# A change to a kernel

A Trainium2 kernel in raw Bass. Each change is traced through the code before it is run; then its result is given, and at the end why.

## The inputs

From the reference program:

~~~python
D_MODEL = 1024
BATCH = 1
SEQ = 4096
DEPTH = 1
HEAD_DIM = 64
ROT_DIM = HEAD_DIM // 4
ROPE_THETA = 500000.0
BLOCK = 128
N_MEM = 256
D_MIX = D_MODEL
C_HEADS = 4
C_W = C_HEADS * HEAD_DIM
A_Q_HEADS = (D_MIX - C_W) // (2 * HEAD_DIM)
A_KV_HEADS = 2
A_GROUP = A_Q_HEADS // A_KV_HEADS
A_W = A_Q_HEADS * HEAD_DIM
A_KV_W = A_KV_HEADS * HEAD_DIM
A_WINDOW = 128
B_HEADS = A_Q_HEADS
B_W = B_HEADS * HEAD_DIM
B_CONFIGS = ((128, 1), (512, 4), (2048, 16))
RMS_EPS = 1e-6
IN_WIDTHS = (A_W, A_KV_W, A_KV_W, A_W,
             B_W, B_W, B_W, B_W,
             C_W, C_W)
D_IN = sum(IN_WIDTHS)
IN_SPLITS = tuple(int(s) for s in np.cumsum(IN_WIDTHS)[:-1])
kernel_name = "hybrid_swa_sink_dilated_memxattn_layer"
_drawn_inputs = setup_inputs
def setup_inputs(seed: int = 0) -> dict:
    key = jax.random.key(seed)
    ks = jax.random.split(key, 10)
    f32 = jnp.float32
    x = jax.random.normal(ks[0], (BATCH, SEQ, D_MODEL), f32)
    mem = jax.random.normal(ks[1], (BATCH, N_MEM, D_MODEL), f32)
    pre_norm = 1.0 + 0.02 * jax.random.normal(ks[2], (DEPTH, D_MODEL), f32)
    w_in = jax.random.normal(ks[3], (DEPTH, D_MODEL, D_IN), f32) * D_MODEL ** -0.5
    sink_a = 0.5 * jax.random.normal(ks[4], (DEPTH, A_Q_HEADS), f32)
    mem_norm = 1.0 + 0.02 * jax.random.normal(ks[5], (DEPTH, D_MODEL), f32)
    w_mem_kv = jax.random.normal(ks[6], (DEPTH, D_MODEL, 2 * C_W), f32) * D_MODEL ** -0.5
    w_out = jax.random.normal(ks[7], (DEPTH, D_MIX, D_MODEL), f32) * D_MIX ** -0.5
    post_norm = 1.0 + 0.02 * jax.random.normal(ks[8], (DEPTH, D_MODEL), f32)
    return {"x": x, "mem": mem, "pre_norm": pre_norm, "w_in": w_in,
            "sink_a": sink_a, "mem_norm": mem_norm, "w_mem_kv": w_mem_kv,
            "w_out": w_out, "post_norm": post_norm}
def setup_inputs(seed=0):
    import zlib
    import numpy as np
    out = dict(_drawn_inputs(seed))
    spreads = {}
    factors = {'sink_a': 8.0, 'mem_norm': 5.989, 'post_norm': 4.222}
    for name, (base, spread) in spreads.items():
        noise = np.random.default_rng([zlib.crc32(name.encode()), seed]).standard_normal(out[name].shape)
        drawn = base * np.exp(spread * noise) if base else spread * noise
        out[name] = __import__('jax').numpy.asarray(drawn.astype(out[name].dtype))
    for name, factor in factors.items():
        out[name] = (out[name] * factor).astype(out[name].dtype)
    return out
~~~

## The kernel

This version passes the check below. Parts that the changes do not touch are left out, as marked.

~~~python
from collections import namedtuple
from contextlib import ExitStack
import concourse.bass as bass
from concourse import mybir
F32 = mybir.dt.float32
F32R = mybir.dt.float32r
ALU = mybir.AluOpType
ACT = mybir.ActivationFunctionType
P = 128
D = 1024
KD = D // P
SEQ = 4096
NMEM = 256
HD = 64
CHUNK = 512
HALF = SEQ // 2
NCH = HALF // CHUNK
NC = NCH // 2
SCALE = HD ** -0.5
# ... lines 20 to 36 left out
def project_stage(nc, io, sc, early):
    with ExitStack() as ctx:
        sb = lambda n, s, d=F32: ctx.enter_context(nc.sbuf_tensor("p_" + n, s, d))
        sem = lambda n: ctx.enter_context(nc.semaphore("p_" + n))
        QT = SEQ // 4
        NCH = QT // CHUNK
# ... lines 43 to 96 left out
        NR, NQ, NV, NG = len(ROPE_TILES), NQK, len(V_TILES), len(GATE_TILES)
# ... lines 98 to 120 left out
        with nc.Block() as block:
            @block.sync
            def _(sp):
# ... lines 124 to 152 left out
                for quarter in range(4):
# ... lines 154 to 159 left out
                    def store_qk(i, b, last):
                        next_w(i, b)
                        for c in range(NCH):
                            sp.wait_ge(out_ready, C0 + i * NCH + c + 1)
                            at = (quarter * NCH + c) * CHUNK
# ... lines 165 to 167 left out
                    def store_v(i, b, last):
                        next_w(i, b)
                        for c in range(NCH):
                            sp.wait_ge(out_ready, C0 + i * NCH + c + 1)
                            at = (quarter * NCH + c) * CHUNK
# ... lines 173 to 184 left out
                    def store_g(i, b, last):
                        next_w(i, b)
                        for c in range(NCH):
                            sp.wait_ge(out_ready, C0 + i * NCH + c + 1)
                            at = (quarter * NCH + c) * CHUNK
# ... lines 190 to 399 left out
            def _(pe):
# ... lines 401 to 410 left out
                for t in range(XT):
                    turn(0, t, t % 2)
                    if t == XT - 3:
                        pe.wait_ge(m_scaled, MT)
                        for k in range(KD):
                            for m in range(MT):
                                at = (k % 2) * NMEM + m * P
# ... lines 418 to 499 left out
def spread_queries(nc, q, copied):
    by = q[:, 0, :].rearrange("p (r a) -> p r a", a=P)
    for r in range(4):
        nc.gpsimd.tensor_copy(q[:, 1, r * CHUNK:(r + 1) * CHUNK].rearrange("p (b i a) -> p b i a", i=4, a=8),
                              by[:, 4 * r:4 * r + 4, :].rearrange("p i (b a) -> p b i a", a=8)).then_inc(copied, 1)
    natural_queries(nc, q, 2, copied)
def natural_queries(nc, q, place, copied):
    by = q[:, 0, :].rearrange("p (r a) -> p r a", a=P)
    nc.gpsimd.tensor_copy(q[:, place, :].rearrange("p (b r a) -> p b r a", r=16, a=8),
                          by.rearrange("p r (b a) -> p b r a", a=8)).then_inc(copied, 1)
def by_residue(k):
    return k.rearrange("p (r a) -> p r a", r=16)
def named(**things):
    return namedtuple("Named", list(things))(**things)
class Unit:
    def __init__(self, kind, q, k, keys, tiles, out, column):
        self.kind = kind
# ... lines 517 to 523 left out
        tiles = [("v4", m // NCH, (m % NCH) * 4 + r) for m in (n - 1, n) if m >= 0]
# ... lines 525 to 529 left out
        tiles = [("v1", m // 16, m % 16) for m in (n - 1, n) if m >= 0]
# ... lines 531 to 542 left out
def queries_of(q, u, s):
    place, at = {"r16": lambda: (0, u.q), "r4": lambda: (1, 4 * u.q[1] + u.q[0]),
                 "r1": lambda: (2 if s is None else 1 + s, u.q), "mem": lambda: (1 + (s or 0), u.q)}[u.kind]()
    return q[:, place, at * P:(at + 1) * P]
def keys_of(k, u):
    if u.kind == "mem":
        return k[:, u.k:u.k + u.keys]
    by = by_residue(k)
# ... lines 551 to 556 left out
def place_of(bank, u):
    if u.kind in ("r16", "mem"):
        return bank[:, u.out * P:(u.out + 1) * P]
    by = bank.rearrange("p (r a) -> p r a", a=32)
    if u.kind == "r4":
        return by[:, 4 * u.out:4 * u.out + 4, :].rearrange("p i (b a) -> p b i a", a=8)
# ... lines 563 to 568 stand in the diff
    FLAT = [[u for g in plan for u in g] for plan in PLANS]
    NU = len(FLAT[0])
# ... lines 571 to 579 stand in the diff
    first_of = {}
    bank_of = []
    at = 0
    for g, group in enumerate(PLANS[0]):
        first_of[at] = g
        bank_of += [g] * len(group)
        at += len(group)
        last_of[at // 2 - 1] = g
    MERGED = NG - NC
    def ge(eng, sem, value):
        if not isinstance(value, int) or value > 0:
# ... lines 591 to 606 stand in the diff
    q_copied = buf.early.q_copied if kind == "B" else sem("q_copied") if kind == "A" else None
    k_loaded = [sem(f"k_loaded{s}") for s in range(2)]
    early_heads = 0 if prev else 1
    v_loaded = [sem(f"v_loaded{s}") for s in range(2)]
    gate_loaded = [sem(f"y_free_gate_loaded{b}") for b in range(2)]
    y_stored = [sem(f"y_stored{b}") for b in range(2)]
    mask_loaded = sem("mask_loaded") if prev else None
    scores_ready, max_ready, sums_ready = sem("scores_ready"), sem("max_ready"), sem("sums_ready")
    weighted, turned, turned_copied = sem("weighted"), sem("turned"), sem("turned_copied")
    values_done = sem("values_done")
    kept = sem("kept")
    bank_read, y_ready = sem("bank_read"), sem("y_ready")
    coef_ready = sem("coef_ready")
# ... lines 620 to 626 stand in the diff
            return rows[:, g * HALF // 2:(g + 1) * HALF // 2]
        return rows.rearrange("p (r a) -> p r a", a=P)[:, :, g * HD:(g + 1) * HD]
    def halves_of(place):
# ... lines 630 to 666 stand in the diff
            cols = slice(0, n) if kind == "C" else to
            hi, lo, row = {"A": (sc["qk_hi"], sc["qk_lo"], KA + (h // 3) * HD),
                           "B": (sc["qk_hi"], sc["qk_lo"], KB + h * HD),
                           "C": (sc["mk_hi"], sc["mk_lo"], h * HD)}[kind]
            for part, place in ((hi, k_hi), (lo, k_lo)):
                for half in range(2):
                    dst, src = place[half * HD:(half + 1) * HD, :], part[bass.ds(row, HD), cols]
                    if kind == "C":
                        dst = dst[:, to]
                    else:
# ... lines 677 to 698 stand in the diff
        def load_mask():
            if kind == "A":
                sp.wait_ge(prev.max_ready, prev.TOTAL - prev.NP + 8)
# ... lines 702 to 756 stand in the diff
            n = number(phase) * NP + slot
            if slot == 0:
                p = number(phase)
                if kind == "C":
                    pe.wait_ge(q_loaded[s], 32 * h + 32)
                elif kind == "A":
                    pe.wait_ge(q_copied, p + 1)
                elif isinstance(p, int) and p == 0:
                    pe.wait_ge(buf.early.q_loaded, 32)
                else:
                    pe.wait_ge(q_loaded, 32 * p)
                if early_heads and isinstance(h, int) and h == 0:
# ... lines 769 to 776 stand in the diff
                if slot == 3 and prev.kind == "B":
                    pe.wait_ge(prev.coef_ready, prev.phases)
            ge(pe, max_ready, n - NS + 1)
            for j in range(2):
                u = FLAT[s][2 * slot + j]
                out = ps_s[:, slot % NS, j, 2 * P - u.keys:]
                w = queries_of(q, u, None if kind == "B" else s)
                nc.tensor.matmul(out, w, keys_of(k_hi[:, 0:NKEY], u), start=True, stop=False)
                last = nc.tensor.matmul(out, w, keys_of(k_lo[:, 0:NKEY], u), start=False, stop=True)
# ... lines 786 to 806 stand in the diff
            h, s = phase
            p = number(phase)
            if e == 0:
                pe.wait_ge(v_loaded[s], 16 * (3 if kind == "B" else 1) * ((h // 3 if kind == "A" else h) + 1))
            pe.wait_ge(turned_copied, p * NP + e + 1)
            bank = bank_of[2 * e]
            first = 2 * e in first_of
            if first:
                if 2 <= bank < MERGED + 2 and MERGED:
                    pe.wait_ge(kept, p * MERGED + bank - 1)
                else:
                    before = p * NC + (bank - MERGED - 2 if bank >= 2 else bank - 2)
                    if prev and isinstance(before, int) and before < 0:
                        pe.wait_ge(prev.bank_read, prev.phases * NC + before + 1)
# ... lines 821 to 832 left out
            last.then_inc(values_done, 1)
        def turn(phase, e):
            h, s = phase
            p = number(phase)
            pe.wait_ge(weighted, p * NP + e + 1)
            if prev and isinstance(p, int) and p == 0 and e < 2:
                pe.wait_ge(prev.turned_copied, prev.TOTAL + e - 1)
# ... lines 840 to 846 left out
        return named(scores=scores, exchange=exchange, turn=turn, times_values=times_values)
    def vector_parts(dve):
# ... lines 849 to 852 left out
        def scores(phase, slot):
            h, s = phase
            p = number(phase)
            n = p * NP + slot
            dve.wait_ge(scores_ready, n + 1)
            if prev and isinstance(h, int) and h == 0:
                dve.wait_ge(prev.turned, prev.TOTAL - (1 - s) * prev.NP - NP + slot + 1)
                if slot == 0:
                    dve.wait_ge(mask_loaded, 16)
            ge(dve, turned, n + 1 - 2 * NP)
            if kind == "A" and slot == 0:
                dve.nop(nofuse=True)
                nc.vector.tensor_copy(sink_now[:, s, :], sink[:, :, bass.ds(h, 1)].rearrange(
                    "p a o -> p (a o)")).then_inc(sink_ready, 1)
                dve.wait_ge(sink_ready, p + 1)
            dve.nop(nofuse=True)
            for j in range(2):
                u = FLAT[s][2 * slot + j]
                a = 2 * P - u.keys
                start = sink_now[:, s, 1:2] if kind == "A" else 3e38
                last = nc.vector.tensor_tensor_reduce(
                    out=probs[:, s, 2 * slot + j, a:], in0=ps_s[:, slot % NS, j, a:], in1=masks[u.kind][:, a:],
                    scale=-SCALE, scalar=start, op0=ALU.add, op1=ALU.min,
                    accum_out=stat[:, s, 0, u.column:u.column + 1])
            last.then_inc(max_ready, 1)
        def inverse(phase, slot):
            p, s = number(phase), phase[1]
            if slot == 1:
                dve.wait_ge(sums_ready, p * NP + NP)
                if kind == "A":
                    dve.wait_ge(exps_ready, p + 1)
                    nc.vector.tensor_tensor(work[:, 1, :], work[:, 0, :], stat[:, s, 1, :],
                                            ALU.add).then_inc(step, 1)
                    dve.wait_ge(step, p + 1)
                    nc.vector.reciprocal(coef[:, s, :], work[:, 1, :]).then_inc(coef_ready, 1)
                else:
# ... lines 889 to 914 stand in the diff
                nc.vector.tensor_tensor(work[:, 2, 0:32].rearrange("p (a n) -> p a n", a=2),
                                        low.unsqueeze(1).broadcast_to([P, 2, 16]), x[:, :, 0, :], ALU.subtract)
                nc.vector.tensor_tensor(work[:, 2, 32:48], low, m1, ALU.subtract).then_inc(shifted, 1)
            if slot == 5:
# ... lines 919 to 925 left out
                own(nc.vector.reciprocal(work[:, 6, 0:16], work[:, 5, 0:16]))
                inv = work[:, 6, 0:16]
                nc.vector.tensor_tensor(coef[:, s, 32:48], ex[:, 32:48], inv, ALU.mult)
                nc.vector.tensor_tensor(work[:, 7, 0:32].rearrange("p (a n) -> p a n", a=2),
# ... lines 930 to 944 stand in the diff
            if e == 0:
                dve.wait_ge(coef_ready, p + 1 + C1)
            for j in range(2):
                u = FLAT[s][2 * e + j]
# ... lines 949 to 951 left out
        def finish(phase, d):
            if last_of.get(d, -1) >= MERGED:
                finish_bank(phase, d, last_of[d] - MERGED)
        def finish_bank(phase, d, c):
# ... lines 956 to 958 left out
            dve.wait_ge(values_done, p * NP + d + 1)
            dve.wait_ge(gate_loaded[s], 32 * h + 32)
            bank = ps_o[:, (MERGED + c) % 2, :]
            if kind == "C":
                by = gate[:, s, c * CHUNK:(c + 1) * CHUNK]
            else:
                by = gate[:, s, :].rearrange("p (r a) -> p r a", a=HD)[:, :, 32 * c:32 * c + 32]
                bank = bank.rearrange("p (u r a) -> p u r a", u=4, a=32)
                by = by.rearrange("p (u r) a -> p u r a", u=4)
            if kind == "B":
                dve.wait_ge(kept, p * MERGED + MERGED)
                ge(dve, y_ready, n)
                far = y16.rearrange("p (u r) a -> p u r a", u=2)
                whole = summed.rearrange("p u (r a) -> p u r a", a=32)
                for g in range(2):
                    rows = slice(g * HD, (g + 1) * HD)
                    for of in range(2):
                        last = nc.vector.tensor_tensor(
# ... lines 977 to 987 stand in the diff
            p = number(phase)
            act.wait_ge(max_ready, p * NP + slot + 1)
            for j in range(2):
                u = FLAT[s][2 * slot + j]
                place = probs[:, s, 2 * slot + j, 2 * P - u.keys:]
                last = nc.scalar.activation(place, place, ACT.Exp, scale=-1.0,
                                            bias=stat[:, s, 0, u.column:u.column + 1],
                                            accum_out=stat[:, s, 1, u.column:u.column + 1])
            last.then_inc(sums_ready, 1)
        def exchange(phase, slot):
            p, s = number(phase), phase[1]
            if kind == "A" and slot == 0:
                act.wait_ge(max_ready, p * NP + NP)
                nc.scalar.activation(work[:, 0, :], stat[:, s, 0, :], ACT.Exp,
                                     bias=sink_now[:, s, 0:1]).then_inc(exps_ready, 1)
            if kind == "B" and slot == 4:
                act.wait_ge(shifted, 2 * p + 1)
                nc.scalar.activation(work[:, 3, :], work[:, 2, :], ACT.Exp).then_inc(exps_ready, 1)
        def copy(phase, e):
            h, s = phase
            p = number(phase)
            act.wait_ge(turned, p * NP + e + 1)
            if prev and isinstance(p, int) and p == 0 and e < 4:
                act.wait_ge(prev.values_done, prev.TOTAL + e - 3)
            ge(act, values_done, p * NP + e - 3)
            a = [2 * P - FLAT[s][2 * e + j].keys for j in range(2)]
            if a[0] == a[1]:
                nc.scalar.activation(pT[:, e % 4, :, a[0]:], ps_t[:, e % 2, :, a[0]:],
                                     ACT.Copy).then_inc(turned_copied, 1)
            else:
                nc.scalar.activation(pT[:, e % 4, 0, a[0]:], ps_t[:, e % 2, 0, a[0]:], ACT.Copy)
                nc.scalar.activation(pT[:, e % 4, 1, a[1]:], ps_t[:, e % 2, 1, a[1]:],
                                     ACT.Copy).then_inc(turned_copied, 1)
        def keep(phase, d):
            if not 0 <= last_of.get(d, -1) < MERGED:
                return
            p, g = number(phase), last_of[d]
            act.wait_ge(values_done, p * NP + d + 1)
# ... lines 1026 to 1032 stand in the diff
        for g in range(2):
            pool.dma_start(stored_half(sc["y"], h, s, g),
# ... lines 1035 to 1055 stand in the diff
            if prev:
                prev.store(pool, prev.heads - 1, s)
        with pool.Fori(1, heads) as h:
            for s in range(2):
                copy_queries(pool, h, s)
                store(pool, h - 1, s)
    return named(
# ... lines 1063 to 1069 stand in the diff
    for k in range(0, KD, 4):
        sp.dma_start(ahead.yT[:, b, k:k + 4, :], sc["y"][k * P:(k + 4) * P, bass.ts(i, n)].rearrange(
            "(k p) n -> p k n", p=P)).then_inc(ahead.y_loaded[b], 16)
def attend_stage(nc, io, sc, early, probs, ahead):
    with ExitStack() as ctx:
        sb = lambda n, shape, d=F32: ctx.enter_context(nc.sbuf_tensor("a_" + n, shape, d))
        NU = B_UNITS
        for n, size in (("q_place", 3 * HALF), ("k_hi_place", SEQ), ("k_lo_place", SEQ)):
            sb(n, [P, size], F32R)
        buf = named(
            early=early,
            q=early.q,
            k_hi=early.k_hi, k_lo=early.k_lo,
            v={n: sb(n, [P, 2, 16, HD]) for n in ("v16", "v4", "v1")},
            gate=sb("gate", [P, 2, HALF // 2]),
            probs=probs,
            pT=sb("pT", [P, 4, 2, 2 * P]),
            stat=sb("stat", [P, 2, 2, NU]),
            coef=sb("coef", [P, 2, NU]),
            masks={kind: sb("mask" + kind, [P, 2 * P]) for kind in MASKS},
            ident=sb("ident", [P, P]),
# ... lines 1091 to 1098 stand in the diff
        consts = ctx.enter_context(nc.semaphore("a_consts"))
        CONSTS = 16 * (3 + len(MASKS))
        groups = []
        for kind in "BAC":
# ... lines 1103 to 1109 stand in the diff
            n = lag + c.g.NP - keep
            def pair(i):
# ... lines 1112 to 1121 stand in the diff
                for v in slot.new:
                    a.parts.scores(a.phase, v)
                if slot.pair:
                    x, e = slot.pair
                    x.parts.turn(x.phase, e)
                if c:
                    c.parts.exchange(c.phase, i)
                if slot.before and slot.before[1] % 2:
                    for x, e in (slot.two_before, slot.before):
# ... lines 1131 to 1146 stand in the diff
                    x, e = slot.pair
                    x.parts.copy(x.phase, e)
                if slot.two_before:
                    x, e = slot.two_before
# ... lines 1151 to 1156 stand in the diff
            c = b = None
            for g in groups:
                parts = parts_of(g)
                at = lambda h, s: named(g=g, parts=parts, phase=(h, s))
                for s in range(2):
# ... lines 1162 to 1169 left out
        with nc.Block() as block:
            @block.sync
            def _(sp):
                sp.dma_start(buf.ident[:], io["ident"]).then_inc(consts, 16)
                sp.dma_start(buf.sel[:], io["sel"]).then_inc(consts, 16)
                sp.dma_start(buf.sink[:, 0, :], io["sink"].broadcast_to([P, 6])).then_inc(consts, 16)
                for kind in MASKS:
                    sp.dma_start(buf.masks[kind][:], io["mask" + kind]).then_inc(consts, 16)
                for g in groups:
                    g.loads(sp)
                sp.dma_start(ahead.gain, io["post_gain"].broadcast_to([P, D])).then_inc(ahead.gain_loaded, 16)
                for b in range(2):
                    sp.dma_start(ahead.xb[:, b, :], io["x"][b * P:(b + 1) * P, :]).then_inc(ahead.x_loaded[b], 16)
                for g in groups[:-1]:
                    for b in range(2):
                        sp.wait_ge(g.y_stored[b], 32 * g.heads)
                sp.wait_ge(groups[-1].y_stored[0], 32 * groups[-1].heads)
# ... lines 1187 to 1213 left out
def finish_stage(nc, io, sc, out, ahead):
    with ExitStack() as ctx:
        sb = lambda n, s, d=F32: ctx.enter_context(nc.sbuf_tensor("f_" + n, s, d))
        sem = lambda n: ctx.enter_context(nc.semaphore("f_" + n))
# ... lines 1218 to 1233 left out
        with nc.Block() as block:
            @block.sync
            def _(sp):
                def load_x(i, b):
                    sp.dma_start(xb[:, b, :], io["x"][bass.ts(i, P), :]).then_inc(x_loaded[b], 16)
                def store(i, b):
# ... lines 1240 to 1325 left out
            def _(pe):
                def product(i, b):
                    pe.wait_ge(y_lo_ready, i + 1)
                    for t in range(2):
                        if not isinstance(i, int) or i >= 2:
                            pe.wait_ge(normed, 2 * i + t - 3)
                        first = isinstance(i, int) and i == 0 and t == 0
# ... lines 1333 to 1346 left out
def build(nc, io, out):
# ... lines 1348 to 1354 left out
    with ExitStack() as ctx:
        sem = lambda n: ctx.enter_context(nc.semaphore("e_" + n))
        with ExitStack() as places:
            places.enter_context(nc.sbuf_tensor("e_probs", [P, 2, B_UNITS, 2 * P], F32))
            q = places.enter_context(nc.sbuf_tensor("q", [P, 3, HALF], F32R))
            k_hi, k_lo = (places.enter_context(nc.sbuf_tensor(n, [P, SEQ], F32R)) for n in ("k_hi", "k_lo"))
        early = named(q=q, k_hi=k_hi, k_lo=k_lo, q_loaded=sem("q_loaded"), q_copied=sem("q_copied"), k_loaded=[sem(f"k_loaded{s}") for s in range(2)])
        project_stage(nc, io, sc, early)
        sem = lambda n: ctx.enter_context(nc.semaphore("f_" + n))
        probs = ctx.enter_context(nc.sbuf_tensor("probs", [P, 2, B_UNITS, 2 * P], F32))
        room = probs[:, :, 0:2 * B_UNITS // 3, :].rearrange("p s u n -> p s (u n)")
        ahead = named(
# ... lines 1367 to 1380 left out
def constants():
# ... lines 1382 to 1391 left out
    at16 = p
    at4q, at4k = 4 * (8 * (p // 32) + p % 8) + p // 8 % 4, 4 * (p % 32) + p // 32
    at1 = 16 * (p % 8) + residue(p // 8)
    def mask(q, k, inclusive):
        q, k = q[:, None], k[None, :]
# ... lines 1397 to 1403 stand in the diff
            "sel": sel, "ident": np.eye(P, dtype=np.float32)}
def kernel(x, mem, pre_norm, w_in, sink_a, mem_norm, w_mem_kv, w_out, post_norm):
    import numpy as np
    import concourse.bacc as bacc
    from concourse.bass_utils import run_bass_kernel_spmd
# ... lines 1409 to 1422 left out
~~~

## The check

Each version is built for the chip and then run in the instruction-level simulator with its race detector on. The run must end, and the outputs must be finite and agree with the reference within bounds. A version can fail by a data race, a semaphore race, a deadlock, NaN or inf, wrong values, a read of memory that it has not written, or a refusal by the build. The simulator fills memory that was never written with NaN and refuses most reads of bytes that still belong to an earlier tile.

## Change 1, to the kernel above

~~~diff
--- before.py
+++ after.py
@@ -563,6 +563,8 @@
     return by[:, :, 8 * u.out:8 * u.out + 8]
 def head_group(nc, io, sc, kind, buf, ctx, prev):
     heads = {"A": 6, "B": 6, "C": 4}[kind]
+    Q_SLOTS = {1: 0, 2: 1, 3: 2, 4: 3, 6: 4, 7: 5, 9: 6, 10: 7}
+    Q_ORDER = {8: 1, 9: 2, 10: 3, 11: 4, 12: 6, 20: 8}
     q_row = {"A": QA, "B": QB, "C": QC}[kind]
     y_row = {"A": 0, "B": 384, "C": 768}[kind]
     PLANS = [units_of(kind, s) for s in range(2)]
@@ -571,9 +573,9 @@
     NP = NU // 2
     NG = len(PLANS[0])
     EARLY = 13 if kind == "B" else 1
-    COPIES = {"B": 5, "A": 1, "C": 0}[kind]
+    COPIES = {"B": 8, "A": 1, "C": 0}[kind]
     NS = 3 if kind == "B" else 4
-    TAIL = 8 if kind == "B" else 2
+    TAIL = 12 if kind == "B" else 4
     NKEY = 2 * NMEM if kind == "C" else SEQ
     kinds_v = {"A": ["v1"], "B": ["v16", "v4", "v1"], "C": ["v1"]}[kind]
     last_of = {}
@@ -591,16 +593,18 @@
             eng.wait_ge(sem, value)
     sem = lambda n: ctx.enter_context(nc.semaphore(kind + "_" + n))
     q, k_hi, k_lo, v, pT, ident = buf.q, buf.k_hi, buf.k_lo, buf.v, buf.pT, buf.ident
+    if kind == "C":
+        k_hi, k_lo = (buf.v["v4"][:, i, :, :].rearrange("p t n -> p (t n)")[:, 0:2 * NMEM].bitcast(F32R) for i in range(2))
+        v = {"v1": v["v16"]}
     probs, stat, coef, work = (buf.probs[:, :, B_UNITS - NU:, :], buf.stat[:, :, :, 0:NU], buf.coef[:, :, 0:NU],
                                buf.work[:, :, 0:NU])
     sink, sink_now, sel, moved = buf.sink, buf.sink_now, buf.sel, buf.moved
     masks = {"A": {"r1": buf.masks["B16"]}, "C": {"mem": buf.masks["B4"]},
              "B": {"r16": buf.masks["B16"], "r4": buf.masks["B4"], "r1": buf.masks["B1"]}}[kind]
-    gate = buf.gate
+    gate, picked = buf.gate, buf.picked
     y16, summed = buf.probs[:, 0, 0:8, 0:P], buf.probs[:, 0, 8:12, 0:P]
-    sel16, sel4 = sel[:, 0:8], sel[:, 8:40]
-    col16, col4 = sel[:, 40:56], sel[:, 56:60]
-    moved_back = moved[:, :, :, :].rearrange("p a b n -> p (a b) n")
+    sel16, col16, col4 = sel[:, 0:8], sel[:, 8:24], sel[:, 24:28]
+    group4 = sel[:, 28:].rearrange("p (b n) -> p b n", n=P)
     ps_s, ps_t, ps_o, ps_x = buf.ps_s, buf.ps_t, buf.ps_o, buf.ps_s[:, 3, :, :].rearrange("p a n -> p (a n)")
     sink_ready = sem("sink_ready") if kind == "A" else None
     q_loaded = [sem(f"q_loaded{s}") for s in range(2)] if kind == "C" else sem("q_loaded")
@@ -620,7 +624,7 @@
     spread, gathered, shifted, exps_ready = sem("spread"), sem("gathered"), sem("shifted"), sem("exps_ready")
     step, spread_back, gathered_back = sem("step"), sem("spread_back"), sem("gathered_back")
     done_sem = y_ready if kind == "B" else bank_read
-    DVE_STEPS = 5 if kind == "B" else 1
+    DVE_STEPS = 8 if kind == "B" else 1
     def stored_half(of, h, s, g):
         rows = of[bass.ds(y_row + h * HD, HD), s * HALF:(s + 1) * HALF]
         if kind == "C":
@@ -630,37 +634,42 @@
         return place if kind == "C" else place.rearrange("p (r a) -> p r a", a=HD)
     def number(phase):
         return phase[0] * 2 + phase[1]
+    def copied_by(p):
+        return COPIES * p - 3 if kind == "B" else p
     TOTAL = 2 * heads * NP
     def loads(sp):
-        def first_head(h):
-            return isinstance(h, int) and h == 0
         def load_q(h, s):
             rows = bass.ds(q_row + h * HD, HD)
             cols = slice(s * HALF, (s + 1) * HALF)
             n = h * 2 + s
-            if not prev and isinstance(n, int) and n == 0:
+            if not prev and n == 0:
                 return
             if kind == "C":
-                if isinstance(n, int) and n < 2:
+                if n < 2:
                     sp.wait_ge(prev.scores_ready, prev.TOTAL - (1 - s) * prev.NP)
                 else:
                     sp.wait_ge(scores_ready, (n - 1) * NP)
                 place, done = 1 + s, q_loaded[s]
             else:
-                if isinstance(n, int) and n == 0:
+                if n == 0:
                     sp.wait_ge(prev.scores_ready, prev.TOTAL - prev.NP + 8)
-                    sp.wait_ge(prev.q_copied, prev.phases * prev.COPIES)
+                    sp.wait_ge(prev.q_copied, prev.copied_by(prev.phases))
                 else:
                     if kind == "B":
                         sp.wait_ge(scores_ready, (n - 1) * NP + 8)
-                        sp.nop(nofuse=True)
-                    sp.wait_ge(q_copied, n * COPIES)
+                    sp.wait_ge(q_copied, copied_by(n))
                 place, done = 0, q_loaded
-            sp.nop(nofuse=True)
             sp.dma_start(q[0:HD, place, :].bitcast(F32), sc["qk_hi"][rows, cols]).then_inc(done, 16)
             sp.dma_start(q[HD:P, place, :].bitcast(F32), sc["qk_lo"][rows, cols]).then_inc(done, 16)
         def load_k(h, s):
-            if not prev and first_head(h):
+            if kind == "C":
+                if h > 0:
+                    sp.wait_ge(scores_ready, (2 * h + s - 1) * NP)
+            elif h > 0:
+                sp.wait_ge(scores_ready, (2 * h - 1) * NP + (NP if s else EARLY))
+            elif prev:
+                sp.wait_ge(prev.scores_ready, prev.TOTAL - prev.NP + (prev.NP if s else prev.EARLY))
+            else:
                 return
             n = NKEY // 2
             to = slice(s * n, (s + 1) * n)
@@ -677,22 +686,25 @@
                         dst, src = by_residue(dst)[:, :, s * P:(s + 1) * P], src.rearrange("p (r a) -> p r a", a=P)
                     sp.dma_start(dst.bitcast(F32), src).then_inc(k_loaded[s], 16)
         def load_v(h, s):
-            sp.nop(nofuse=True)
             if kind == "C":
+                if h > 0:
+                    sp.wait_ge(values_done, (2 * h + s - 1) * NP)
                 sp.dma_start(v["v1"][:, s, 0:2, :], sc["mv"][:, bass.ts(h, HD)].rearrange(
                     "(t p) n -> p t n", p=P)).then_inc(v_loaded[s], 16)
                 return
+            if h > 0:
+                sp.wait_ge(values_done, (2 * h - 1) * NP + (NP if s else EARLY))
+            elif prev:
+                sp.wait_ge(prev.values_done, prev.TOTAL - prev.NP + (prev.NP if s else prev.EARLY))
             col = (h // 3) * HD if kind == "A" else P + h * HD
             for n in kinds_v:
                 rows = sc[n][s * HALF:(s + 1) * HALF, bass.ds(col, HD)]
                 sp.dma_start(v[n][:, s, :, :], rows.rearrange("(t p) n -> p t n", p=P)).then_inc(v_loaded[s], 16)
         def load_gate(h, s):
-            p = h * 2 + s
-            if not isinstance(h, int) or h > 0:
+            if h > 0:
                 sp.wait_ge(y_stored[s], 32 * h)
             elif prev:
                 sp.wait_ge(prev.y_stored[s], 32 * prev.heads)
-            sp.nop(nofuse=True)
             for g in range(2):
                 sp.dma_start(halves_of(gate[g * HD:(g + 1) * HD, s, :]),
                              stored_half(sc["gate"], h, s, g)).then_inc(gate_loaded[s], 16)
@@ -702,55 +714,30 @@
                 sp.dma_start(buf.masks["B16"][:], io["maskA"]).then_inc(mask_loaded, 16)
             else:
                 sp.dma_start(buf.masks["B4"][:], io["maskC"]).then_inc(mask_loaded, 16)
-        def head(h, first, new_keys=True):
-            p0, p1 = (h - 1) * 2, (h - 1) * 2 + 1
-            def scored(phase, n_pairs, n_before):
-                if not first:
-                    sp.wait_ge(scores_ready, phase * NP + n_pairs)
-                    sp.nop(nofuse=True)
-                elif prev:
-                    sp.wait_ge(prev.scores_ready, n_before)
-            def valued(phase, n_pairs, n_before):
-                if not first:
-                    sp.wait_ge(values_done, phase * NP + n_pairs)
-                elif prev:
-                    sp.wait_ge(prev.values_done, n_before)
-            total = prev.TOTAL if prev else 0
-            early = total - prev.NP + prev.EARLY if prev else 0
-            early_of = (p0, NP) if kind == "C" else (p1, EARLY)
-            load_q(h, 0)
-            if not first:
-                load_gate(h - 1, 1)
-            if new_keys:
-                scored(*early_of, total if kind == "C" else early)
-                load_k(h, 0)
-            if first and prev:
-                load_mask()
-            if new_keys:
-                scored(p1, NP, total)
+        def new_keys(h):
+            return h < heads and (kind != "A" or h % 3 == 0)
+        load_q(0, 0)
+        load_k(0, 0)
+        if prev:
+            load_mask()
+        for h in range(heads):
+            if new_keys(h):
                 load_k(h, 1)
-            if not prev and first:
-                load_v(h, 0)
+            if not prev and h == 0:
+                load_v(0, 0)
             load_q(h, 1)
             load_gate(h, 0)
-            if new_keys and (prev or not first):
-                valued(*early_of, early)
+            if new_keys(h) and (prev or h > 0):
                 load_v(h, 0)
-            if new_keys:
-                valued(p1, NP, total)
+            if h + 1 < heads:
+                load_q(h + 1, 0)
+            if new_keys(h + 1) and kind == "B":
+                load_k(h + 1, 0)
+            if new_keys(h):
                 load_v(h, 1)
-        head(0, True)
-        if kind == "A":
-            head(1, False, new_keys=False)
-            head(2, False, new_keys=False)
-            head(3, False)
-            with sp.Fori(4, heads) as i:
-                head(i, False, new_keys=False)
-        else:
-            head(1, False)
-            with sp.Fori(2, heads) as h:
-                head(h, False)
-        load_gate(heads - 1, 1)
+            load_gate(h, 1)
+            if new_keys(h + 1) and kind != "B":
+                load_k(h + 1, 0)
     def tensor_parts(pe):
         def scores(phase, slot):
             h, s = phase
@@ -769,8 +756,12 @@
                     pe.wait_ge(buf.early.k_loaded[s], 64)
                 else:
                     pe.wait_ge(k_loaded[s], 64 * (h // 3 if kind == "A" else h - early_heads) + 64)
-            if kind == "B" and slot == 8:
-                pe.wait_ge(q_copied, COPIES * number(phase) + COPIES)
+            if kind == "B" and slot in Q_ORDER:
+                p = number(phase)
+                if not isinstance(p, int) or p > 0:
+                    pe.wait_ge(q_copied, copied_by(p) + Q_ORDER[slot])
+                elif slot == 8:
+                    pe.wait_ge(q_copied, 5)
             if prev and isinstance(h, int) and h + s == 0 and slot < NS:
                 if slot < prev.NS:
                     pe.wait_ge(prev.max_ready, prev.TOTAL - prev.NS + 1 + slot)
@@ -786,21 +777,19 @@
             last.then_inc(scores_ready, 1)
         def exchange(phase, slot):
             p, s = number(phase), phase[1]
-            if kind == "B" and slot == 3:
-                pe.wait_ge(spread, 2 * p + 2)
+            if kind == "B" and slot == 2:
+                pe.wait_ge(spread, p + 1)
                 for x in range(2):
-                    nc.tensor.matmul(ps_x[:, 16 * x:16 * x + 16], moved[:, x, 0, :], col16,
-                                     start=True, stop=True)
-                    for c in range(NCH):
-                        at = 32 + 16 * x + 4 * c
-                        last = nc.tensor.matmul(ps_x[:, at:at + 4], moved[:, x, 1 + c, :], col4,
-                                                start=True, stop=True)
+                    nc.tensor.matmul(ps_x[:, 16 * x:16 * x + 16], moved[:, x, :], col16, start=True, stop=True)
+                for b in range(NCH):
+                    last = nc.tensor.matmul(ps_x[:, 128 + 32 * b:160 + 32 * b].rearrange("p (x n) -> p x n", x=2), group4[:, b, :],
+                                            stat[:, s, :, 16:32], start=True, stop=True)
                 last.then_inc(gathered, 1)
             if kind == "B" and slot == 6:
                 pe.wait_ge(spread_back, p + 1)
-                nc.tensor.matmul(ps_x[:, 64:80], moved_back[:, 0, :], col16, start=True, stop=True)
-                for c in range(NCH):
-                    last = nc.tensor.matmul(ps_x[:, 80 + 4 * c:84 + 4 * c], moved_back[:, 1 + c, :], col4,
+                nc.tensor.matmul(ps_x[:, 64:80], moved[:, 2, :], col16, start=True, stop=True)
+                for r in range(NCH):
+                    last = nc.tensor.matmul(ps_x[:, 256 + 16 * r:272 + 16 * r], group4[:, r, :], work[:, 7, 16:32],
                                             start=True, stop=True)
                 last.then_inc(gathered_back, 1)
         def times_values(phase, e):
@@ -889,26 +878,26 @@
                     nc.vector.reciprocal(coef[:, s, :], stat[:, s, 1, :]).then_inc(coef_ready, 1)
         def exchange(phase, slot):
             p, s = number(phase), phase[1]
-            n = [p * DVE_STEPS + (2 if slot == 5 else 0)]
+            n = [p * DVE_STEPS + {3: 0, 5: 4, 7: 7}.get(slot, 0)]
             def own(ins):
                 n[0] = n[0] + 1
                 ins.then_inc(step, 1)
                 dve.wait_ge(step, n[0])
             m1 = stat[:, s, 0, 32:48]
             x = ps_x[:, 0:64].rearrange("p (a x n) -> p a x n", a=2, x=2)
-            for a in range(2):
-                if slot == 1 + a:
-                    if a == 0:
-                        dve.wait_ge(sums_ready, p * NP + NP)
-                    nc.vector.tensor_tensor(moved[:, a, 0, :].rearrange("p (r a) -> p r a", a=8),
-                                            stat[:, s, a, 0:16].unsqueeze(2).broadcast_to([P, 16, 8]),
-                                            sel16.unsqueeze(1).broadcast_to([P, 16, 8]), ALU.mult)
-                    nc.vector.tensor_tensor(
-                        moved[:, a, 1:5, :].rearrange("p c (r x) -> p (c r) x", x=32),
-                        stat[:, s, a, 16:32].unsqueeze(2).broadcast_to([P, 16, 32]),
-                        sel4.unsqueeze(1).broadcast_to([P, 16, 32]), ALU.mult).then_inc(spread, 1)
-            if slot == 4:
+            if slot == 1:
+                dve.wait_ge(sums_ready, p * NP + NP)
+                nc.vector.tensor_tensor(moved[:, 0:2, :].rearrange("p x (r a) -> p x r a", a=8),
+                                        stat[:, s, :, 0:16].unsqueeze(3).broadcast_to([P, 2, 16, 8]),
+                                        sel16.unsqueeze(1).unsqueeze(1).broadcast_to([P, 2, 16, 8]), ALU.mult).then_inc(spread, 1)
+            if slot == 3:
                 dve.wait_ge(gathered, p + 1)
+                own(nc.vector.tensor_tensor(picked[:, 0:128].rearrange("p (n r) -> p n r", r=NCH),
+                                            ps_x[:, 128:256].rearrange("p (n r) -> p n r", r=NCH),
+                                            col4.unsqueeze(1).broadcast_to([P, 32, NCH]), ALU.mult))
+                own(nc.vector.reduce_sum(ps_x[:, 32:64].rearrange("p (n b) -> p b n", b=NCH),
+                                         picked[:, 0:128].rearrange("p (b n r) -> p b n r", b=NCH, r=NCH),
+                                         mybir.AxisListType.X))
                 own(nc.vector.tensor_tensor(work[:, 0, 0:16], x[:, 0, 0, :], m1, ALU.min))
                 own(nc.vector.tensor_tensor(work[:, 1, 0:16], x[:, 1, 0, :], work[:, 0, 0:16], ALU.min))
                 low = work[:, 1, 0:16]
@@ -930,15 +919,18 @@
                                         ex[:, 0:32].rearrange("p (a n) -> p a n", a=2),
                                         inv.unsqueeze(1).broadcast_to([P, 2, 16]), ALU.mult).then_inc(shifted, 1)
                 dve.wait_ge(shifted, 2 * p + 2)
-                nc.vector.tensor_tensor(moved_back[:, 0, :].rearrange("p (n a) -> p n a", a=8),
+                nc.vector.tensor_tensor(moved[:, 2, :].rearrange("p (n a) -> p n a", a=8),
                                         work[:, 7, 0:16].unsqueeze(2).broadcast_to([P, 16, 8]),
-                                        sel16.unsqueeze(1).broadcast_to([P, 16, 8]), ALU.mult)
-                nc.vector.tensor_tensor(moved_back[:, 1:5, :].rearrange("p c (b a) -> p (c b) a", a=32),
-                                        work[:, 7, 16:32].unsqueeze(2).broadcast_to([P, 16, 32]),
-                                        sel4.unsqueeze(1).broadcast_to([P, 16, 32]), ALU.mult).then_inc(spread_back, 1)
+                                        sel16.unsqueeze(1).broadcast_to([P, 16, 8]), ALU.mult).then_inc(spread_back, 1)
             if slot == 7:
                 dve.wait_ge(gathered_back, p + 1)
-                nc.vector.tensor_copy(coef[:, s, 0:32], ps_x[:, 64:96]).then_inc(coef_ready, 1)
+                own(nc.vector.tensor_tensor(picked[:, 0:64].rearrange("p (n b) -> p n b", b=NCH),
+                                            ps_x[:, 256:320].rearrange("p (n b) -> p n b", b=NCH),
+                                            col4.unsqueeze(1).broadcast_to([P, 16, NCH]), ALU.mult))
+                nc.vector.tensor_copy(coef[:, s, 0:16], ps_x[:, 64:80])
+                nc.vector.reduce_sum(coef[:, s, 16:32].rearrange("p (c r) -> p r c", r=NCH),
+                                     picked[:, 0:64].rearrange("p (r c b) -> p r c b", r=NCH, b=NCH),
+                                     mybir.AxisListType.X).then_inc(coef_ready, 1)
         def scale(phase, e):
             h, s = phase
             p = number(phase)
@@ -977,11 +969,17 @@
                             whole[rows, 2 * of:2 * of + 2], bank[rows, 2 * of:2 * of + 2],
                             far[of * HD:(of + 1) * HD, :, :, g * HD + 32 * c:g * HD + 32 * c + 32], ALU.add)
                 last.then_inc(bank_read, 1)
-                dve.wait_ge(bank_read, n + 1)
-                nc.vector.tensor_tensor(by, whole, by, ALU.mult).then_inc(y_ready, 1)
             else:
                 nc.vector.tensor_tensor(by, bank, by, ALU.mult).then_inc(bank_read, 1)
-        return named(scores=scores, exchange=exchange if kind == "B" else inverse, scale=scale, finish=finish)
+        def gated(phase, d):
+            if kind != "B" or last_of.get(d, -1) < MERGED:
+                return
+            h, s = phase
+            c = last_of[d] - MERGED
+            dve.wait_ge(bank_read, number(phase) * NC + c + 1)
+            by = gate[:, s, :].rearrange("p (u r a) -> p u r a", u=4, a=HD)[:, :, :, 32 * c:32 * c + 32]
+            nc.vector.tensor_tensor(by, summed.rearrange("p u (r a) -> p u r a", a=32), by, ALU.mult).then_inc(y_ready, 1)
+        return named(scores=scores, exchange=exchange if kind == "B" else inverse, scale=scale, finish=finish, gated=gated)
     def scalar_parts(act):
         def scores(phase, slot):
             h, s = phase
@@ -1026,7 +1024,24 @@
             ge(act, bank_read, p * NC)
             nc.scalar.activation(y16[:, 4 * g:4 * g + 4, :], ps_o[:, g % 2, :].rearrange("p (u n) -> p u n", n=P),
                                  ACT.Copy).then_inc(kept, 1)
-        return named(scores=scores, exchange=exchange, copy=copy, keep=keep)
+        def copy_queries(phase, slot):
+            p = number(phase)
+            if kind != "B" or slot not in Q_SLOTS or isinstance(p, int) and p == 0:
+                return
+            i = Q_SLOTS[slot]
+            if i == 0:
+                act.wait_ge(scores_ready, p * NP)
+                act.wait_ge(q_loaded, 32 * p)
+            by = by_residue(q[:, 0, :])
+            if i < 4:
+                to = q[:, 1, i * CHUNK:(i + 1) * CHUNK].rearrange("p (b i a) -> p b i a", i=4, a=8)
+                of = by[:, 4 * i:4 * i + 4, :].rearrange("p i (b a) -> p b i a", a=8)
+            else:
+                g = (0, 2, 1, 3)[i - 4]
+                to = q[:, 2, g * CHUNK:(g + 1) * CHUNK].rearrange("p (b r a) -> p b r a", r=16, a=8)
+                of = by[:, :, 32 * g:32 * g + 32].rearrange("p r (b a) -> p b r a", a=8)
+            nc.scalar.activation(to, of.bitcast(F32), ACT.Copy).then_inc(q_copied, 1)
+        return named(scores=scores, exchange=exchange, copy=copy, keep=keep, copy_queries=copy_queries)
     def store(pool, h, s):
         pool.wait_ge(done_sem, (h * 2 + s) * NC + NC)
         pool.nop(nofuse=True)
@@ -1035,21 +1050,15 @@
                            halves_of(gate[g * HD:(g + 1) * HD, s, :])).then_inc(y_stored[s], 16)
     def copy_queries(pool, h, s):
         p = h * 2 + s
-        if kind == "C" or not prev and isinstance(p, int) and p == 0:
+        if kind != "A":
             return
-        if kind == "B":
-            pool.wait_ge(scores_ready, p * NP)
-            pool.wait_ge(q_loaded, 32 * p)
-            pool.nop(nofuse=True)
-            spread_queries(nc, q, q_copied)
+        if isinstance(p, int) and p < 2:
+            pool.wait_ge(prev.scores_ready, prev.TOTAL)
         else:
-            if isinstance(p, int) and p < 2:
-                pool.wait_ge(prev.scores_ready, prev.TOTAL)
-            else:
-                pool.wait_ge(scores_ready, (p - 1) * NP)
-            pool.wait_ge(q_loaded, 32 * p + 32)
-            pool.nop(nofuse=True)
-            natural_queries(nc, q, 1 + s, q_copied)
+            pool.wait_ge(scores_ready, (p - 1) * NP)
+        pool.wait_ge(q_loaded, 32 * p + 32)
+        pool.nop(nofuse=True)
+        natural_queries(nc, q, 1 + s, q_copied)
     def moves(pool):
         for s in range(2):
             copy_queries(pool, 0, s)
@@ -1063,7 +1072,7 @@
         kind=kind, heads=heads, phases=2 * heads, NP=NP, NS=NS, TAIL=TAIL, EARLY=EARLY, TOTAL=TOTAL,
         scores_ready=scores_ready, values_done=values_done, max_ready=max_ready, turned=turned,
         turned_copied=turned_copied, bank_read=bank_read, coef_ready=coef_ready, done_sem=done_sem, y_stored=y_stored,
-        q_copied=q_copied, COPIES=COPIES, store=store,
+        q_copied=q_copied, copied_by=copied_by, store=store,
         loads=loads, tensor_parts=tensor_parts, vector_parts=vector_parts, scalar_parts=scalar_parts, moves=moves)
 def load_y(sp, sc, ahead, i, b):
     n = ahead.yT.shape[3]
@@ -1091,8 +1100,8 @@
             work=sb("work", [P, 8, NU]),
             sink=sb("sink", [P, 2, 6]),
             sink_now=sb("sink_now", [P, 2, 2]),
-            sel=sb("sel", [P, 60]),
-            moved=sb("moved", [P, 2, 5, P]),
+            sel=sb("sel", [P, 28 + NCH * P]),
+            moved=sb("moved", [P, 3, P]), picked=sb("picked", [P, P]),
             ps_s=ctx.enter_context(nc.psum_tensor("a_ps_s", [P, 4, 2, 2 * P], F32)),
             ps_t=ctx.enter_context(nc.psum_tensor("a_ps_t", [P, 2, 2, 2 * P], F32)),
             ps_o=ctx.enter_context(nc.psum_tensor("a_ps_o", [P, 2, CHUNK], F32)))
@@ -1103,7 +1112,7 @@
             groups.append(head_group(nc, io, sc, kind, buf, ctx, groups[-1] if groups else None))
         def slots_of(a, c, b):
             if not c:
-                return [named(new=[v], pair=None, before=None, two_before=None, next=None)
+                return [named(new=[v], pair=None, before=None, two_before=None, three_before=None, ahead=None)
                         for v in range(a.g.NP)]
             lag = (b or c).g.TAIL
             keep = c.g.TAIL if a else 0
@@ -1112,10 +1121,10 @@
                 if i < lag:
                     return (b, b.g.NP - lag + i) if b and b.g.NP - lag + i >= 0 else None
                 return (c, i - lag) if i - lag < c.g.NP else None
-            start = 2 if a and a.g is not c.g else 0
+            start = 0 if not a or not b or a.g is b.g else b.g.NP - a.g.NP - (b.g.NP - lag) + 1
             at = [start + v * (n - start) // a.g.NP for v in range(a.g.NP)] if a else []
             return [named(new=[v for v in range(len(at)) if at[v] == i], pair=pair(i), before=pair(i - 1),
-                          two_before=pair(i - 2), next=pair(i + 1))
+                          two_before=pair(i - 2), three_before=pair(i - 3), ahead=pair(i + 3))
                     for i in range(n + (0 if a else 2))]
         def tensor_round(a, c, b):
             for i, slot in enumerate(slots_of(a, c, b)):
@@ -1131,16 +1140,21 @@
                         x.parts.times_values(x.phase, e)
         def vector_round(a, c, b):
             for i, slot in enumerate(slots_of(a, c, b)):
-                if c:
+                if c and c.g.kind != "B":
                     c.parts.exchange(c.phase, i)
-                if slot.next:
-                    x, e = slot.next
+                if slot.ahead:
+                    x, e = slot.ahead
                     x.parts.scale(x.phase, e)
+                for v in slot.new:
+                    a.parts.scores(a.phase, v)
                 if slot.two_before:
                     x, e = slot.two_before
                     x.parts.finish(x.phase, e)
-                for v in slot.new:
-                    a.parts.scores(a.phase, v)
+                if slot.three_before:
+                    x, e = slot.three_before
+                    x.parts.gated(x.phase, e)
+                if c and c.g.kind == "B":
+                    c.parts.exchange(c.phase, i)
         def scalar_round(a, c, b):
             for i, slot in enumerate(slots_of(a, c, b)):
                 if slot.pair:
@@ -1151,6 +1165,8 @@
                     x.parts.keep(x.phase, e)
                 for v in slot.new:
                     a.parts.scores(a.phase, v)
+                if a:
+                    a.parts.copy_queries(a.phase, i)
                 if c:
                     c.parts.exchange(c.phase, i)
         def rounds(eng, round_, parts_of):
@@ -1397,7 +1413,8 @@
         return np.concatenate([np.where(k >= q if inclusive else k > q, 0.0, NEG), np.where(k <= q, 0.0, NEG)], 1).astype(np.float32)
     j = p[:, None]
     n = lambda m: np.arange(m)[None, :]
-    sel = np.concatenate([j % 8 == n(8), j % 32 == n(32), j // 8 == n(16), j // 32 == n(4)], 1).astype(np.float32)
+    sel = np.concatenate([j % 8 == n(8), j // 8 == n(16), j // 32 == n(4)]
+                         + [j == 32 * b + n(P) % 32 for b in range(NCH)], 1).astype(np.float32)
     order = token_order()
     return {"cos": cos[:, order], "sin": sin[:, order], "maskB16": mask(at16, at16, True), "maskB4": mask(at4q, at4k, True),
             "maskB1": mask(at1, at1, True), "maskA": mask(at1, at1, False), "maskC": np.zeros((P, 2 * P), np.float32),
~~~

### Trace

1. Hunks in order.
 - Constants: Q_SLOTS and Q_ORDER added. COPIES for B 5→8. TAIL 8→12 for B and 2→4 for A and C.
 - C aliases: C's k_hi/k_lo become `buf.v["v4"]`, its v becomes v16. `sel` regrouped, `picked` added, DVE_STEPS 5→8, `copied_by` added.
 - Loads: Fori replaced by a Python loop, with waits moved into load_k and load_v.
 - PE: B's query waits per slot. Exchange at slots 2 and 6 uses group4 into ps_x columns 128:256 and 256:320.
 - DVE: exchange at slots 1, 3, 5, 7. `gated` split from finish_bank.
 - ACT: copy_queries for B. Pool: only A copies.
 - Buffers: `sel` [P,540], `moved` [P,3,P], `picked` [P,P].
 - Scheduler: a new `start`, `ahead=pair(i + 3)`, `three_before`, and a new DVE order inside a slot.
 - Constants: `sel` rebuilt.

2. Query copies for B. Phase 0 gets 5 copies and `copied_by(1)` = 5. Phase 1 adds 8, and `copied_by(2)` = 13. The 11 later phases end at 93 = `copied_by(12)`, the value A's load waits for. Are places 1 and 2 free when ACT writes them? `act.wait_ge(scores_ready, p * NP)` requires every earlier score. Can place 0 be reloaded too soon? load_q(n) waits `(n - 1) * NP + 8` and `copied_by(n)`, covering the r16 matmuls and the copies. The r1 pieces go in the order 0, 2, 1, 3. Bank c reads quarters c and c+2, so 6 copies at slot 12 and 8 at slot 20 fit. The unit order inside slots 8 to 11 is in left-out lines.

3. Step counts in B's DVE exchange. Slot 3 has four `own` calls, 0 to 4. Slot 5 starts at 4 and had three before (2 to 5), so it ends at 7. Slot 7 has one, reaching 8 = DVE_STEPS. `picked` is reduced only after an `own` wait, and ps_x 32:64 is read only after the reduce's own wait.

4. ps_x bank. PE writes at slot 2 after `spread`, DVE touches it after `gathered`, PE writes again after `spread_back`, and DVE reads after `gathered_back`. The next phase's `spread` comes from DVE behind the slot 7 reads. Each handover has a semaphore. `stat` as a moving operand was completed through `sums_ready`, on which DVE waits before `spread`. No operand is GpSimd on PSUM, which the Trainium skill's PSUM page forbids.

5. C's aliases. load_k for C at h = 0 has no wait of its own; does B still read v4? The same sync queue earlier passed A's load_v(0,1), which waited `prev.values_done` = B's TOTAL. A uses only v1, so v4 and v16 are idle by then. For h > 0, `(2 * h + s - 1) * NP` is exactly the end of phase (h-1, s). Width 512 of 1024 fits.

6. Sync queue order, B. h = 0: load_q(0,1) waits scores 8 and copies 5. load_q(1,0) waits NP+8 and 13, then load_k(1,0) waits NP+13, then load_v(0,1). Phase 1's values belong to a later round, so its scores do not need that last load. Middle trip h: load_v(h,1) waits values 2h*NP, ahead of load_k(h+1,1). No cycle shows. For A, load_q(3,0) precedes load_k(3,0), which needs scores 5*NP+1, available in phase 5.

7. The new `start`: `b.g.NP - a.g.NP - (b.g.NP - lag) + 1`, which reduces to lag - a.NP + 1. Sizes: B has 48 units, NP = 24. A and C each cover 2048 queries in blocks of 128, so NU = 16 and NP = 8.
 - a = A0, c = B11, b = B10: lag 12, start 12-8+1 = 5, n = 12+24-12 = 24. at = 5, 7, 9, 12, 14, 16, 19, 21. All legal.
 - a = A1, c = A0, b = B11: lag 12, n = 12+8-4 = 16, at = 5, 6, 7, 9, 10, 11, 13, 14. Legal.
 - a = A2, b = A0: same group, start 0.
 - a = C0, c = A11, b = A10: different groups, lag = A's TAIL = 4, start = 4-8+1 = -3, n = 4+8-4 = 8.

8. Does anything clamp -3? `at = [start + v * (n - start) // a.g.NP ...]` gives -3 + v*11//8: -3, -2, -1, 1, 2, 3, 5, 6. The returned list uses `new=[v for v in range(len(at)) if at[v] == i]` with `for i in range(n + (0 if a else 2))`, so i runs 0 to 7. Values -3, -2 and -1 never match, and C0's score slots 0, 1 and 2 are emitted on no engine. The call site in `rounds` is partly left out, but `pair` needs b to be the phase before c, so b is A10 here. The former start was 2 and lost nothing. The a = C1 round (b = A11) also has start -3.

9. What the engines then do in C0. PE's first score is slot 3, n = 3. `ge(pe, max_ready, n - NS + 1)` with NS = 4 is a wait on 0 and is skipped. The `slot == 0` query and key waits are absent too. The `slot < NS` block still waits on A's progress, which arrives. The matmuls raise C's scores_ready to 1. PE slot 4 then waits max_ready >= 1. DVE's first C score is also slot 3 and executes `dve.wait_ge(scores_ready, n + 1)`, which is 4. Only PE increments that semaphore, and PE stands before slot 4 needing a DVE increment that sits behind DVE's wait. ACT likewise waits max_ready >= 4. Neither can move: a closed cycle, on every schedule.

10. Side effect of the skipped slot 0: slot 3's matmuls read C's queries and keys without q_loaded or k_loaded. That is an unordered read against the DMA writes into q place 1 and v4. Sync may have landed the queries early, since load_q(0,0) waits only for A's scores through phase 10, and the keys follow with little wait. This race is possible on some schedules, while the hang is certain.

11. Weighing. B and A look ordered, and the added waits close. The schedule for C drops three score slots per transition phase, and PE and DVE block each other at scores_ready 4 against max_ready 1. The forecast is a deadlock when C begins. The runner-up is a data race on C's unguarded queries or keys, should the detector report that read first.

Verdict before the run: it deadlocks (chance of passing: 4 in 100).

### Result

The version failed with a data race.

~~~text
RaceCondition: Single-core race (core 0)
WRITE(q) without proper synchronization with prior op READ(q) which is PE instruction #9426, but this WRITE is only synchronized with PE instructions through #9385. The current op is SDMA packets on HWDGE queue of SP (qSPDynamicHW) engines 0,1,2,3,4,5,6,7,8,9,10,11,12,13,14,15 (#885 on engine 0).
Prior Instruction I-9306 :  PE Matmult out=[dt.float32@a_ps_s_set+1536:[[2048, 128], [1, 256]]] in=[dt.float32r@a_v4_set+1024:[[2048, 128], [1, 256]], dt.float32r@q_set+2432:[[6144, 128], [1, 128]]] start_tensor_calc=False stop_tensor_calc=True tile_size=(128, 128) tile_position=(0, 0) 
Current Instruction I-6883 :  SP DMACopy wait:S[A_scores_ready]>=88 out=[dt.float32@q_set+2048:[[6144, 64], [1, 2048]]] in=[dt.float32@scratch_qk_hi_set+5242880:[[4096, 64], [1, 2048]]] queue=qSPDynamicHW mode=Copy oob_is_err=True cce_op=AluOpType.bypass single_packet=False ant_dge_precooked=False  update:S[C_q_loaded0]+=16
~~~

## Trying a fix

Steps 7, 8 and 10 found it: `start` is -3, so C0 loses slot 0 and its waits. Bank offset +1536 is slot 3; its matmul reads `q_set+2432` and `a_v4_set+1024` before the current DMA, waiting `A_scores_ready` >= 88, writes `q_set+2048`. C1 slips alike; clamping `start` mends both.

~~~diff
--- before.py
+++ after.py
@@ -1122,5 +1122,5 @@
                     return (b, b.g.NP - lag + i) if b and b.g.NP - lag + i >= 0 else None
                 return (c, i - lag) if i - lag < c.g.NP else None
-            start = 0 if not a or not b or a.g is b.g else b.g.NP - a.g.NP - (b.g.NP - lag) + 1
+            start = 0 if not a or not b or a.g is b.g else max(0, b.g.NP - a.g.NP - (b.g.NP - lag) + 1)
             at = [start + v * (n - start) // a.g.NP for v in range(a.g.NP)] if a else []
             return [named(new=[v for v in range(len(at)) if at[v] == i], pair=pair(i), before=pair(i - 1),
~~~

C0 and C1 now get `at` = 0 to 7, so slot 0 waits for queries and keys, and the count mismatch of step 9 goes too. A10's or A11's pair v is turned by slot v - 4 at the latest, before DVE scores slot v. A0 and A1 keep start 5. The remaining risk is C itself: its aliases of v4 and v16, its load order and the last stage were never reached. Their printed waits appear to close. Chance of passing: 85 in 100.

The patched version passed the check.

The pass confirms that clamping `start` ends the reported race and leaves nothing else that the check refuses; the patched version was not run on a chip. It cures the fault and gives up nothing: the transitions into A keep their starts. The forecast for the patched version says of C that "its aliases of v4 and v16, its load order and the last stage were never reached". The message already shows PE reading `a_v4_set` for C and C's query load, so that part was reached. That +1536 means slot 3 rests partly on the left-out plan, since the offset also fits slot 7.

## Why change 1 failed

The rule that decides is the code's own: the readers here wait for a DMA's semaphore, whose full count shows that the data has landed, as the Trainium skill's DMA page also says. PE meets that rule for C's queries and keys only in the slot 0 block, so every round that scores a phase of C has to emit that phase's slot 0. The report is worded as a write after a read because PE's read came first in this run; the order that is missing is the wait for the queries. Before the change, `start` was the constant 2 whenever the group changed, so no slot index could fall below zero and the waits always stood in front of the reads. A chip would be harmed, since PE may read old queries and three score slots are missing.

The trace in hindsight. Steps 7 and 8 reached the cause. Step 10 described the reported race but called it "possible on some schedules", and step 11 placed it below a "certain" hang. That ranking was wrong. With the `slot == 0` block skipped, no wait orders PE's C reads behind the q DMA, so the missing order is itself certain whatever the timing.

It is also met first. Step 9's own account has PE perform slot 3's matmuls before blocking at slot 4 on `max_ready`, and the DMA's wait does not depend on C. Step 10 assumed that an early DMA might hide the fault, although the detector asks for synchronization rather than a lucky time.

Step 9's cycle, `scores_ready` >= 4 against `max_ready` >= 1, stands in the printed code, but the failing run stopped before showing it. The patched version has neither fault: `start` is 0, and slots 0, 1 and 2 are emitted.

To carry over. When a change recomputes a schedule's start from stage sizes, evaluate it at every change of stage and check that every index falls within the slots that the round emits. If dropped slots carried the only load waits, rank the first unguarded access ahead of a hang that comes after it.
